# Retimed emission of the second head group's softmax and value products in the attention layers

A Trainium2 kernel in Tile, reviewed for correctness before it was run.

## The reference

~~~python
import math
import jax, jax.numpy as jnp
from jax import lax
import numpy as np
D_MODEL = 1024
BATCH = 1
SEQ = 256
DEPTH = 4
N_MIXERS = 3
N_RET = (DEPTH + 2) // 3
N_MOBA = (DEPTH + 1) // 3
N_DIFF = DEPTH // 3
RET_HEADS = 4
RET_DK = D_MODEL // RET_HEADS
RET_DV = 2 * RET_DK
RET_CHUNK = 128
ROPE_BASE = 10000.0
ATTN_HEADS = 16
HEAD_DIM = D_MODEL // ATTN_HEADS
MOBA_BLOCK = 256
MOBA_TOPK = 3
MOBA_Q_CHUNK = 16
DIFF_HEADS = ATTN_HEADS // 2
DIFF_V_DIM = 2 * HEAD_DIM
ATTN_Q_BLOCK = 128
REL_BUCKETS = 32
REL_MAX_EXACT = REL_BUCKETS // 2
REL_MAX_DISTANCE = 1024
D_FF = 4 * D_MODEL
EPS = 1e-6
NEG = -1e30
kernel_name = "hybrid_retention_moba_diffattn_trunk"
def _rmsnorm(x, w):
    xf = x.astype(jnp.float32)
    y = xf * lax.rsqrt(jnp.mean(xf * xf, axis=-1, keepdims=True) + EPS)
    return y.astype(x.dtype) * w
def _rel_bucket(dist):
    n = jnp.maximum(dist, 0)
    nf = jnp.maximum(n, 1).astype(jnp.float32)
    large = REL_MAX_EXACT + (jnp.log(nf / REL_MAX_EXACT) / math.log(REL_MAX_DISTANCE / REL_MAX_EXACT)
                             * (REL_BUCKETS - REL_MAX_EXACT)).astype(jnp.int32)
    large = jnp.minimum(large, REL_BUCKETS - 1)
    return jnp.where(n < REL_MAX_EXACT, n, large)
def _rotary(x):
    S, d = x.shape[2], x.shape[3]
    inv_freq = ROPE_BASE ** (-jnp.arange(0, d, 2, dtype=jnp.float32) / d)
    ang = jnp.arange(S, dtype=jnp.float32)[:, None] * inv_freq[None, :]
    cos, sin = jnp.cos(ang), jnp.sin(ang)
    x1, x2 = x[..., : d // 2], x[..., d // 2:]
    return jnp.concatenate([x1 * cos - x2 * sin, x1 * sin + x2 * cos], axis=-1)
def _squared_relu_mlp(h, w_up, w_down):
    u = jax.nn.relu(h @ w_up)
    return (u * u) @ w_down
def _retention_mixer(h, w_in, w_out):
    B, S, _ = h.shape
    H, dk, dv, C = RET_HEADS, RET_DK, RET_DV, RET_CHUNK
    N = S // C
    proj = (h @ w_in).astype(jnp.float32)
    q, k, v, g = jnp.split(proj, [H * dk, 2 * H * dk, 2 * H * dk + H * dv], axis=-1)
    q = _rotary(q.reshape(B, S, H, dk).transpose(0, 2, 1, 3))
    k = _rotary(k.reshape(B, S, H, dk).transpose(0, 2, 1, 3)) * (dk ** -0.5)
    v = v.reshape(B, S, H, dv).transpose(0, 2, 1, 3)
    log_gamma = jnp.log(1.0 - 2.0 ** (-5.0 - jnp.arange(H, dtype=jnp.float32)))
    pos = jnp.arange(C, dtype=jnp.float32)
    rel = pos[:, None] - pos[None, :]
    inner_decay = jnp.where(rel >= 0, jnp.exp(jnp.maximum(rel, 0.0)[None] * log_gamma[:, None, None]), 0.0)
    qc = q.reshape(B, H, N, C, dk)
    kc = k.reshape(B, H, N, C, dk)
    vc = v.reshape(B, H, N, C, dv)
    s_in = jnp.einsum('bhnid,bhnjd->bhnij', qc, kc) * inner_decay[:, None]
    inner = jnp.einsum('bhnij,bhnjv->bhniv', s_in, vc)
    q_dec = qc * jnp.exp((pos + 1.0)[None, :] * log_gamma[:, None])[:, None, :, None]
    k_dec = kc * jnp.exp((C - 1.0 - pos)[None, :] * log_gamma[:, None])[:, None, :, None]
    chunk_decay = jnp.exp(C * log_gamma)[:, None, None]
    def step(state, xs):
        qn, kn, vn = xs
        out = jnp.einsum('bhid,bhdv->bhiv', qn, state)
        state = state * chunk_decay + jnp.einsum('bhjd,bhjv->bhdv', kn, vn)
        return state, out
    xs = (jnp.moveaxis(q_dec, 2, 0), jnp.moveaxis(k_dec, 2, 0), jnp.moveaxis(vc, 2, 0))
    _, cross = lax.scan(step, jnp.zeros((B, H, dk, dv), jnp.float32), xs)
    o = (inner + jnp.moveaxis(cross, 0, 2)).reshape(B, H, S, dv)
    o = o * lax.rsqrt(jnp.mean(o * o, axis=-1, keepdims=True) + EPS)
    o = o.transpose(0, 2, 1, 3).reshape(B, S, H * dv)
    return ((jax.nn.silu(g) * o) @ w_out).astype(h.dtype)
def _moba_mixer(h, w_in, q_norm_w, k_norm_w, w_out, rel_bias):
    B, S, _ = h.shape
    H, d, BS, QC = ATTN_HEADS, HEAD_DIM, MOBA_BLOCK, MOBA_Q_CHUNK
    proj = h @ w_in
    q, k, v = jnp.split(proj, 3, axis=-1)
    q = _rmsnorm(q.reshape(B, S, H, d), q_norm_w).transpose(0, 2, 1, 3).astype(jnp.float32) * (d ** -0.5)
    k = _rmsnorm(k.reshape(B, S, H, d), k_norm_w).transpose(0, 2, 1, 3).astype(jnp.float32)
    v = v.reshape(B, S, H, d).transpose(0, 2, 1, 3)
    NB = -(-S // BS)
    pad = NB * BS - S
    k_pad = jnp.pad(k, ((0, 0), (0, 0), (0, pad), (0, 0)))
    v_pad = jnp.pad(v, ((0, 0), (0, 0), (0, pad), (0, 0)))
    kb = k_pad.reshape(B, H, NB, BS, d)
    vb = v_pad.reshape(B, H, NB, BS, d)
    k_mean = kb.mean(axis=3)
    topk = min(MOBA_TOPK, NB)
    bias_t = rel_bias.T.astype(jnp.float32)
    head_idx = jnp.arange(H)[None, :, None, None, None]
    in_block = jnp.arange(BS)
    gather = jax.vmap(jax.vmap(lambda blocks, ix: blocks[ix]))
    def chunk(c):
        t0 = c * QC
        b = t0 // BS
        t = t0 + jnp.arange(QC)
        qc = lax.dynamic_slice_in_dim(q, t0, QC, axis=2)
        gate = jnp.einsum('bhqd,bhnd->bhqn', qc, k_mean)
        gate = jnp.where(jnp.arange(NB) < b, gate, NEG)
        _, idx = lax.top_k(gate, topk)
        valid = idx < b
        k_sel = gather(kb, idx)
        v_sel = gather(vb, idx)
        s_sel = jnp.einsum('bhqd,bhqkjd->bhqkj', qc, k_sel)
        kpos = idx[..., None] * BS + in_block
        s_sel = s_sel + bias_t[head_idx, _rel_bucket(t[:, None, None] - kpos)]
        s_sel = jnp.where(valid[..., None], s_sel, NEG)
        k_own = lax.dynamic_slice_in_dim(k_pad, b * BS, BS, axis=2)
        v_own = lax.dynamic_slice_in_dim(v_pad, b * BS, BS, axis=2)
        dist = t[:, None] - (b * BS + in_block)[None, :]
        s_own = jnp.einsum('bhqd,bhjd->bhqj', qc, k_own) + bias_t[:, _rel_bucket(dist)]
        s_own = jnp.where(dist >= 0, s_own, NEG)
        scores = jnp.concatenate([s_sel.reshape(B, H, QC, topk * BS), s_own], axis=-1)
        p = jax.nn.softmax(scores, axis=-1)
        p_sel = p[..., : topk * BS].reshape(B, H, QC, topk, BS)
        p_own = p[..., topk * BS:]
        return (jnp.einsum('bhqkj,bhqkjd->bhqd', p_sel, v_sel)
                + jnp.einsum('bhqj,bhjd->bhqd', p_own, v_own))
    outs = lax.map(chunk, jnp.arange(S // QC))
    o = outs.transpose(1, 2, 0, 3, 4).reshape(B, H, S, d).transpose(0, 2, 1, 3).reshape(B, S, H * d)
    return (o @ w_out).astype(h.dtype)
def _diff_mixer(h, w_in, q_norm_w, k_norm_w, lambdas, subln_w, w_out, rel_bias, lambda_init):
    B, S, _ = h.shape
    H2, d, QB = 2 * DIFF_HEADS, HEAD_DIM, ATTN_Q_BLOCK
    proj = h @ w_in
    q, k, v = jnp.split(proj, 3, axis=-1)
    q = _rmsnorm(q.reshape(B, S, H2, d), q_norm_w).transpose(0, 2, 1, 3).astype(jnp.float32) * (d ** -0.5)
    k = _rmsnorm(k.reshape(B, S, H2, d), k_norm_w).transpose(0, 2, 1, 3).astype(jnp.float32)
    v = v.reshape(B, S, DIFF_HEADS, DIFF_V_DIM).transpose(0, 2, 1, 3)
    lam = lambdas.astype(jnp.float32)
    lambda_full = jnp.exp(jnp.sum(lam[0] * lam[1])) - jnp.exp(jnp.sum(lam[2] * lam[3])) + lambda_init
    bias_t = rel_bias.T.astype(jnp.float32)
    kpos = jnp.arange(S)
    def block(c):
        t0 = c * QB
        t = t0 + jnp.arange(QB)
        qb = lax.dynamic_slice_in_dim(q, t0, QB, axis=2)
        dist = t[:, None] - kpos[None, :]
        s = jnp.einsum('bhqd,bhkd->bhqk', qb, k) + bias_t[:, _rel_bucket(dist)]
        s = jnp.where(dist >= 0, s, NEG)
        p = jax.nn.softmax(s, axis=-1).reshape(B, DIFF_HEADS, 2, QB, S)
        attn = p[:, :, 0] - lambda_full * p[:, :, 1]
        return jnp.einsum('bhqk,bhkv->bhqv', attn, v)
    outs = lax.map(block, jnp.arange(S // QB))
    o = outs.transpose(1, 2, 0, 3, 4).reshape(B, DIFF_HEADS, S, DIFF_V_DIM)
    o = _rmsnorm(o, subln_w) * (1.0 - lambda_init)
    o = o.transpose(0, 2, 1, 3).reshape(B, S, DIFF_HEADS * DIFF_V_DIM)
    return (o @ w_out).astype(h.dtype)
def setup_inputs(seed: int = 0) -> dict:
    key = jax.random.key(seed)
    ks = jax.random.split(key, 18)
    def nrm(k, shape, scale):
        return jax.random.normal(k, shape, jnp.float32) * scale
    D = D_MODEL
    ret_in = 2 * RET_HEADS * RET_DK + 2 * RET_HEADS * RET_DV
    return {
        "x": nrm(ks[0], (BATCH, SEQ, D), 1.0),
        "rel_bias": nrm(ks[1], (REL_BUCKETS, ATTN_HEADS), 0.5),
        "norm1": 1.0 + nrm(ks[2], (DEPTH, D), 0.02),
        "norm2": 1.0 + nrm(ks[3], (DEPTH, D), 0.02),
        "w_up": nrm(ks[4], (DEPTH, D, D_FF), D ** -0.5),
        "w_down": nrm(ks[5], (DEPTH, D_FF, D), D_FF ** -0.5),
        "ret_w_in": nrm(ks[6], (N_RET, D, ret_in), D ** -0.5),
        "ret_w_out": nrm(ks[7], (N_RET, RET_HEADS * RET_DV, D), (RET_HEADS * RET_DV) ** -0.5),
        "moba_w_in": nrm(ks[8], (N_MOBA, D, 3 * ATTN_HEADS * HEAD_DIM), D ** -0.5),
        "moba_q_norm": 1.0 + nrm(ks[9], (N_MOBA, HEAD_DIM), 0.02),
        "moba_k_norm": 1.0 + nrm(ks[10], (N_MOBA, HEAD_DIM), 0.02),
        "moba_w_out": nrm(ks[11], (N_MOBA, ATTN_HEADS * HEAD_DIM, D), (ATTN_HEADS * HEAD_DIM) ** -0.5),
        "diff_w_in": nrm(ks[12], (N_DIFF, D, 3 * ATTN_HEADS * HEAD_DIM), D ** -0.5),
        "diff_q_norm": 1.0 + nrm(ks[13], (N_DIFF, HEAD_DIM), 0.02),
        "diff_k_norm": 1.0 + nrm(ks[14], (N_DIFF, HEAD_DIM), 0.02),
        "diff_lambda": nrm(ks[15], (N_DIFF, 4, HEAD_DIM), 0.1),
        "diff_subln": 1.0 + nrm(ks[16], (N_DIFF, DIFF_V_DIM), 0.02),
        "diff_w_out": nrm(ks[17], (N_DIFF, DIFF_HEADS * DIFF_V_DIM, D), (DIFF_HEADS * DIFF_V_DIM) ** -0.5),
    }
def reference(x, rel_bias, norm1, norm2, w_up, w_down, ret_w_in, ret_w_out,
              moba_w_in, moba_q_norm, moba_k_norm, moba_w_out,
              diff_w_in, diff_q_norm, diff_k_norm, diff_lambda, diff_subln, diff_w_out):
    for i in range(DEPTH):
        kind, j = i % N_MIXERS, i // N_MIXERS
        h = _rmsnorm(x, norm1[i])
        if kind == 0:
            m = _retention_mixer(h, ret_w_in[j], ret_w_out[j])
        elif kind == 1:
            m = _moba_mixer(h, moba_w_in[j], moba_q_norm[j], moba_k_norm[j], moba_w_out[j], rel_bias)
        else:
            lambda_init = 0.8 - 0.6 * math.exp(-0.3 * i)
            m = _diff_mixer(h, diff_w_in[j], diff_q_norm[j], diff_k_norm[j], diff_lambda[j],
                            diff_subln[j], diff_w_out[j], rel_bias, lambda_init)
        x = x + m
        x = x + _squared_relu_mlp(_rmsnorm(x, norm2[i]), w_up[i], w_down[i])
    return x
_drawn_inputs = setup_inputs
def setup_inputs(seed=0):
    import zlib
    import numpy as np
    out = dict(_drawn_inputs(seed))
    spreads = {}
    factors = {'moba_q_norm': 8.0,
     'moba_k_norm': 8.0,
     'diff_q_norm': 8.0,
     'diff_k_norm': 8.0,
     'diff_subln': 8.0}
    for name, (base, spread) in spreads.items():
        noise = np.random.default_rng([zlib.crc32(name.encode()), seed]).standard_normal(out[name].shape)
        drawn = base * np.exp(spread * noise) if base else spread * noise
        out[name] = __import__('jax').numpy.asarray(drawn.astype(out[name].dtype))
    for name, factor in factors.items():
        out[name] = (out[name] * factor).astype(out[name].dtype)
    return out
~~~

## The kernel before

This version read memory that it had not written, or went out of bounds:

~~~text
RuntimeError: Attempt to read data for sbuf tensor oh_6346 (id: 835) accessed memory that's potentially conflicting with
  - oh_3551 (line 461, id: 467)
~~~

~~~python
import math
from contextlib import ExitStack
import numpy as np
import concourse.bass as bass
import concourse.tile as tile
from concourse import mybir
from concourse._compat import with_exitstack
F32 = mybir.dt.float32
F32R = mybir.dt.float32r
I32 = mybir.dt.int32
AF = mybir.ActivationFunctionType
OP = mybir.AluOpType
AX = mybir.AxisListType
P = 128
S = 256
D = 1024
DEPTH = 4
DFF = 4096
KC = D // P
RH, RDK, RDV = 4, 256, 512
AH, HD = 16, 64
NB_REL = 32
EPS = 1e-6
NEG = -1e30
GL = 384
ROWS = 96
@with_exitstack
def trunk(ctx, tc, x_in, rel_bias, norm1, norm2, w_up, w_down, ret_w_in, ret_w_out,
          moba_w_in, moba_q_norm, moba_k_norm, moba_w_out,
          diff_w_in, diff_q_norm, diff_k_norm, diff_lambda, diff_subln, diff_w_out,
          c_ident, c_rd, c_bucket, c_mask, out):
    nc = tc.nc
    PE, ACT, DVE, POOL = nc.tensor, nc.scalar, nc.vector, nc.gpsimd
    PSUM = bass.MemoryType.PSUM
    const = ctx.enter_context(tc.tile_pool(name="const", bufs=1))
    wp = ctx.enter_context(tc.tile_pool(name="wp", bufs=1))
    mp = ctx.enter_context(tc.tile_pool(name="mp", bufs=1))
    pm = ctx.enter_context(tc.tile_pool(name="pm", bufs=4, space=PSUM))
    pa = ctx.enter_context(tc.tile_pool(name="pa", bufs=4, space=PSUM))
    dram = ctx.enter_context(tc.tile_pool(name="dram", bufs=1, space=bass.MemoryType.DRAM))
    ctx.enter_context(tc.manual_schedule())
    NRAW, NPC, LA = 3, 6, 5
    def mm_bank(name):
        return pm.tile([P, 512], F32, tag="mm", name=name)
    def aux_bank(name):
        return pa.tile([P, 512], F32, tag="aux", name=name)
    pending = []
    clock = [0, 0]
    def later(n, fn, *a):
        clock[1] += 1
        pending.append((clock[0] + n, clock[1], fn, a))
    def run_due():
        while True:
            due = sorted(p for p in pending if p[0] <= clock[0])
            if not due:
                return
            p = due[0]
            pending.remove(p)
            p[2](*p[3])
    def tick():
        clock[0] += 1
        run_due()
    specs = []
    def ap2(w, off, dims):
        return bass.AP(tensor=w.tensor, offset=w.offset + off, ap=dims)
    def spec_a(w, base, pitch, c0):
        specs.append((ap2(w, base + c0, [[pitch, P], [P * pitch, 8], [1, 256]]), 8, 256))
    def spec_b(w, base, pitch, c0):
        for kh in range(2):
            specs.append((ap2(w, base + kh * 512 * pitch + c0,
                              [[pitch, P], [P * pitch, 4], [1, 512]]), 4, 512))
    def spec_o(w, base, r0):
        specs.append((ap2(w, base + r0 * D, [[D, P], [P * D, 2], [1, D]]), 2, D))
    def spec_mlp(l):
        def up(s):
            spec_a(w_up, l * D * DFF, DFF, s * 256)
        def down(s):
            spec_o(w_down, l * DFF * D, s * 256)
        up(0)
        for s in range(16):
            if s + 1 < 16:
                up(s + 1)
            down(s)
    for l in range(DEPTH):
        j = l // 3
        if l % 3 == 0:
            pitch, base = 6144, j * D * 6144
            for h in range(RH):
                spec_a(ret_w_in, base, pitch, h * 256)
                spec_a(ret_w_in, base, pitch, 1024 + h * 256)
                spec_b(ret_w_in, base, pitch, 2048 + h * 512)
                spec_b(ret_w_in, base, pitch, 4096 + h * 512)
            for s in range(8):
                spec_o(ret_w_out, j * 2048 * D, s * 256)
        else:
            wi, wo = (moba_w_in, moba_w_out) if l % 3 == 1 else (diff_w_in, diff_w_out)
            for c in (0, 1024, 512, 1536, 2048, 2560):
                spec_b(wi, j * D * 3072, 3072, c)
            for s in range(4):
                spec_o(wo, j * D * D, s * 256)
        spec_mlp(l)
    raws, pieces = {}, {}
    nxt = [0, 0, 0]
    def load_raw():
        i = nxt[0]
        if i >= len(specs):
            return
        nxt[0] += 1
        src, a, b = specs[i]
        raws[i] = wp.tile([P, a, b], F32, tag="raw", name="raw", bufs=NRAW)
        nc.sync.dma_start(raws[i], src)
    def split_piece():
        i = nxt[1]
        r = i // 2
        if r >= len(specs):
            return
        nxt[1] += 1
        _, a, b = specs[r]
        half = raws[r][:, (i % 2) * (a // 2):(i % 2 + 1) * (a // 2), :]
        hi = wp.tile([P, a // 2, b], F32R, tag="hi", name="whi", bufs=NPC)
        lo = wp.tile([P, a // 2, b], F32R, tag="lo", name="wlo", bufs=NPC)
        ACT.activation(hi, half, AF.Copy)
        DVE.tensor_tensor(lo, half, hi.bitcast(F32), op=OP.subtract)
        pieces[i] = (hi, lo)
        if i % 2 == 1:
            load_raw()
    def advance():
        while nxt[1] <= nxt[2] + LA and nxt[1] // 2 < len(specs):
            split_piece()
    def take():
        p = pieces.pop(nxt[2])
        nxt[2] += 1
        return p
    ident = const.tile([P, P], F32, name="ident")
    rows = mp.tile([HD, P], F32, tag="t2k", name="rows", bufs=4)
    X = const.tile([P, 2, D], F32, name="X")
    xf = x_in.rearrange("b s d -> (b s) d")
    ACT.dma_start(ident, c_ident)
    nc.sync.dma_start(X[:, 0, 0:512], xf[0:P, 0:512])
    ACT.dma_start(rows[0:32, :], norm1.rearrange("l (c p) -> (l c) p", p=P))
    nc.sync.dma_start(X[:, 1, 0:512], xf[P:S, 0:512])
    ACT.dma_start(rows[32:64, :], norm2.rearrange("l (c p) -> (l c) p", p=P))
    load_raw()
    for t in range(2):
        nc.sync.dma_start(X[:, t, 512:D], xf[t * P:(t + 1) * P, 512:D])
    for _ in range(1, NRAW):
        load_raw()
    rb = const.tile([NB_REL, AH], F32, name="rb")
    POOL.dma_start(rb, rel_bias)
    rows2 = mp.tile([8, P], F32, tag="t2k", name="rows2", bufs=4)
    POOL.memset(rows2, 0.0)
    for i, w in enumerate((moba_q_norm, moba_k_norm, diff_q_norm, diff_k_norm)):
        for g in range(2):
            POOL.dma_start(rows2[i:i + 1, g * HD:(g + 1) * HD], w)
    POOL.dma_start(rows2[4:5, :], diff_subln)
    W = const.tile([P, HD + 8], F32, name="W")
    wps = aux_bank("wps")
    PE.transpose(wps[:, :HD], rows, ident[:HD, :HD])
    DVE.tensor_copy(W[:, :HD], wps[:, :HD])
    qsc = const.tile([P, 4], F32, name="qsc")
    lam_init = 0.8 - 0.6 * math.exp(-0.3 * 2)
    def head_weights():
        wps2 = aux_bank("wps2")
        PE.transpose(wps2[:, :8], rows2, ident[:8, :8])
        DVE.tensor_copy(W[:, HD:HD + 8], wps2[:, :8])
        DVE.tensor_scalar(qsc[:, 0:1], W[:, 64:65], HD ** -0.5, None, op0=OP.mult)
        DVE.tensor_scalar(qsc[:, 1:2], W[:, 66:67], HD ** -0.5, None, op0=OP.mult)
        DVE.tensor_scalar(qsc[:, 2:3], W[:, 68:69], 1.0 - lam_init, None, op0=OP.mult)
    def wn(l, which, k):
        c = 32 * which + l * KC + k
        return W[:, c:c + 1]
    def small(name, shape):
        return mp.tile(shape, F32, tag="sm_" + name, name=name, bufs=3)
    def rsqrt(y, v, name, eng):
        t = small(name + "_t", list(v.shape))
        eng.tensor_scalar(y.bitcast(I32), v.bitcast(I32), -0.5, 1597463007.0, op0=OP.mult, op1=OP.add)
        for _ in range(3):
            eng.tensor_tensor(t, y, y, op=OP.mult)
            if eng is DVE:
                eng.scalar_tensor_tensor(t, t, -0.5, v, op0=OP.mult, op1=OP.mult)
                eng.scalar_tensor_tensor(y, t, 1.5, y, op0=OP.add, op1=OP.mult)
            else:
                eng.tensor_tensor(t, t, v, op=OP.mult)
                eng.tensor_scalar(t, t, -0.5, 1.5, op0=OP.mult, op1=OP.add)
                eng.tensor_tensor(y, t, y, op=OP.mult)
    junk = const.tile([P, D], mybir.dt.bfloat16, name="junk")
    st = {}
    def norm_new():
        st["hi"] = mp.tile([P, KC, S], F32R, tag="xhi", name="xhi")
        st["lo"] = mp.tile([P, KC, S], F32R, tag="xlo", name="xlo")
    def norm_quarter(l, which, c, t):
        tt = slice(t * P, (t + 1) * P)
        for pair in range(2):
            ps = aux_bank("xt")
            for i in range(2):
                k = c * 4 + pair * 2 + i
                PE.transpose(ps[:, i * P:(i + 1) * P], X[:, t, k * P:(k + 1) * P], ident)
            for i in range(2):
                k = c * 4 + pair * 2 + i
                ACT.activation(st["hi"][:, k, tt], ps[:, i * P:(i + 1) * P], AF.Copy, scale=wn(l, which, k))
            for i in range(2):
                k = c * 4 + pair * 2 + i
                DVE.scalar_tensor_tensor(st["lo"][:, k, tt], ps[:, i * P:(i + 1) * P], wn(l, which, k),
                                         st["hi"][:, k, tt].bitcast(F32), op0=OP.mult, op1=OP.subtract)
    def rms(which):
        ss = small("ss", [P, 2])
        for t in range(2):
            ACT.activation(junk, X[:, t, :], AF.Square, accum_out=ss[:, t:t + 1])
        me = small("me", [P, 2])
        POOL.tensor_scalar(me, ss, 1.0 / D, EPS, op0=OP.mult, op1=OP.add)
        st["me"] = me
        r2 = small("r2", [P, 2])
        DVE.reciprocal(r2, me)
        st["r2"] = r2
        if which == 0:
            r = small("r", [P, 2])
            rsqrt(r, me, "r", POOL)
            st["r"] = r
    def passes(ps, ah, al, bh, bl, first, last):
        PE.matmul(ps, lhsT=ah, rhs=bh, start=first, stop=False, skip_group_check=True)
        PE.matmul(ps, lhsT=ah, rhs=bl, start=False, stop=False, skip_group_check=True)
        PE.matmul(ps, lhsT=al, rhs=bh, start=False, stop=last, skip_group_check=True)
    def mm_a(ps, half, first_of_phase=False):
        if not first_of_phase:
            advance()
        hi, lo = take()
        for m in range(2):
            for kk in range(4):
                k = half * 4 + kk
                passes(ps[:, m * S:(m + 1) * S], hi[:, kk, m * P:(m + 1) * P], lo[:, kk, m * P:(m + 1) * P],
                       st["hi"][:, k, :], st["lo"][:, k, :],
                       half == 0 and m == 0 and kk == 0, half == 1 and m == 1 and kk == 3)
                if first_of_phase and m == 0 and kk == 1:
                    tick()
        tick()
    def mm_b(pst, q, first_of_phase=False):
        if not first_of_phase:
            advance()
        hi, lo = take()
        for kk in range(2):
            k = q * 2 + kk
            for t in range(2):
                tt = slice(t * P, (t + 1) * P)
                passes(pst[t], st["hi"][:, k, tt], st["lo"][:, k, tt], hi[:, kk, :], lo[:, kk, :],
                       q == 0 and kk == 0, q == 3 and kk == 1)
            if first_of_phase and kk == 0:
                tick()
    QUARTERS = ((0, 0), (0, 1), (1, 0), (1, 1))
    def acc_new():
        st["acc"] = {q: mm_bank("acc") for q in QUARTERS}
    def mm_o(q, piece, src, first, last):
        c, t = q
        hi, lo = piece
        uh, ul = src
        tt = slice(t * P, (t + 1) * P)
        cc = slice(c * 512, (c + 1) * 512)
        passes(st["acc"][q], uh[:, tt], ul[:, tt], hi[:, 0, cc], lo[:, 0, cc], first, last)
    def out_piece(src, first):
        advance()
        pc = take()
        for q in QUARTERS:
            mm_o(q, pc, src, first, False)
        tick()
    def finish(srcs, r2, nxt_norm):
        pcs = [take() for _ in srcs]
        if nxt_norm is not None:
            norm_new()
        for q in QUARTERS:
            for i, (pc, src) in enumerate(zip(pcs, srcs)):
                mm_o(q, pc, src, False, i == len(srcs) - 1)
            c, t = q
            xs = X[:, t, c * 512:(c + 1) * 512]
            ps = st["acc"][q]
            if r2 is None:
                DVE.tensor_tensor(xs, ps, xs, op=OP.add)
            else:
                DVE.scalar_tensor_tensor(xs, ps, r2[:, t:t + 1], xs, op0=OP.mult, op1=OP.add)
            if nxt_norm is None:
                nc.sync.dma_start(out.rearrange("b s d -> (b s) d")[t * P:(t + 1) * P, c * 512:(c + 1) * 512], xs)
            else:
                later(2, norm_quarter, nxt_norm[0], nxt_norm[1], c, t)
            tick()
        if nxt_norm is not None:
            later(3, rms, nxt_norm[1])
    def mlp(l):
        U = {}
        def act_u(s, ps):
            u = mp.tile([P, 512], F32, tag="t2k", name="u", bufs=4)
            ACT.activation(u, ps, AF.Relu)
            DVE.scalar_tensor_tensor(u, ps, 0.0, u, op0=OP.max, op1=OP.mult)
            uu = mp.tile([P, 4, S], F32R, tag="p4k", name="uu", bufs=6)
            uh, ul = uu[:, 0:2, :], uu[:, 2:4, :]
            uf = u.rearrange("p (m s) -> p m s", m=2)
            ACT.activation(uh, uf, AF.Copy)
            DVE.tensor_tensor(ul, uf, uh.bitcast(F32), op=OP.subtract)
            U[s] = [(uh[:, m, :], ul[:, m, :]) for m in range(2)]
        def up(s):
            ps = aux_bank("up")
            mm_a(ps, 0, s == 0)
            mm_a(ps, 1)
            act_u(s, ps)
        up(0)
        acc = False
        for s in range(16):
            if s + 1 < 16:
                up(s + 1)
            if not acc:
                acc_new()
                acc = True
            if s < 14:
                for m in range(2):
                    out_piece(U[s][m], s == 0 and m == 0)
                del U[s]
            elif s == 14:
                out_piece(U[s][0], False)
            else:
                finish([U[14][1]] + U[15], st["r2"], (l + 1, 0) if l + 1 < DEPTH else None)
    def retention(l):
        OT = {}
        kd = mp.tile([P, 8, S], F32, tag="kd", name="kd")
        ACT.dma_start(kd[:, 0:6, :], c_rd.rearrange("a p s -> p a s"))
        cos_b = kd[:, 0:1, :].to_broadcast([P, 2, S])
        sin_b = kd[:, 1:2, :].to_broadcast([P, 2, S])
        def rotary(ps, dst):
            v = ps.rearrange("p (m s) -> p m s", m=2)
            a = mp.tile([P, 2, S], F32, tag="t2k", name="ra", bufs=4)
            b = mp.tile([P, 2, S], F32, tag="t2k", name="rb_", bufs=4)
            DVE.tensor_tensor(a, v, cos_b, op=OP.mult)
            DVE.tensor_tensor(b, v, sin_b, op=OP.mult)
            DVE.tensor_tensor(dst[:, 0, :], a[:, 0, :], b[:, 1, :], op=OP.subtract)
            DVE.tensor_tensor(dst[:, 1, :], b[:, 0, :], a[:, 1, :], op=OP.add)
        def scores(h, e):
            ps = aux_bank("s")
            qk = e["qk"]
            for jt, (o, n) in enumerate(((0, S), (P, P))):
                c0 = jt * S
                for c in range(2):
                    PE.matmul(ps[:, c0:c0 + n], lhsT=qk[:, 2 + c, jt * P:(jt + 1) * P],
                              rhs=qk[:, c, o:S], start=c == 0, stop=c == 1)
            s = mp.tile([P, GL], F32, tag="pe", name="s", bufs=9)
            for jt, n in ((0, S), (1, P)):
                c0 = jt * S
                DVE.scalar_tensor_tensor(s[:, c0:c0 + n], ps[:, c0:c0 + n], st["r2"][:, jt:jt + 1],
                                         kd[:, 2 + h, :n], op0=OP.mult, op1=OP.mult)
            e["s"] = s
        def av(h, e):
            s, v = e["s"], e["v"]
            o = [aux_bank("o") for _ in range(2)]
            PE.matmul(o[0], lhsT=s[:, 0:P], rhs=v[:, 0, :], start=True, stop=True)
            PE.matmul(o[1], lhsT=s[:, P:S], rhs=v[:, 0, :], start=True, stop=False)
            PE.matmul(o[1], lhsT=s[:, S:GL], rhs=v[:, 1, :], start=False, stop=True)
            so = small("so", [P, 2])
            for t in range(2):
                ACT.activation(junk[:, :512], o[t], AF.Square, accum_out=so[:, t:t + 1])
            m = small("om", [P, 2])
            POOL.tensor_tensor(m, so, st["r2"], op=OP.mult)
            POOL.tensor_scalar(m, m, 1.0 / RDV, EPS, op0=OP.mult, op1=OP.add)
            f = small("of", [P, 2])
            rsqrt(f, m, "of", POOL)
            POOL.tensor_tensor(f, f, st["r"], op=OP.mult)
            e["o"], e["f"] = o, f
        def gate(h, e, pst):
            g = mp.tile([P, 2, 512], F32, tag="p4k", name="g", bufs=6)
            for t in range(2):
                r = st["r"][:, t:t + 1]
                ACT.activation(g[:, t, :], pst[t], AF.Sigmoid, scale=r)
                DVE.scalar_tensor_tensor(g[:, t, :], pst[t], r, g[:, t, :], op0=OP.mult, op1=OP.mult)
            e["g"] = g
        def gated(h, e, t):
            go = mp.tile([P, 512], F32, tag="t2k", name="go", bufs=4)
            DVE.scalar_tensor_tensor(go, e["o"][t], e["f"][:, t:t + 1], e["g"][:, t, :],
                                     op0=OP.mult, op1=OP.mult)
            e["go", t] = go
        def to_feat(h, e, t):
            if h not in OT:
                OT[h] = (mp.tile([P, 4, S], F32R, tag="ot%d" % h, name="oh"),
                         mp.tile([P, 4, S], F32R, tag="ol%d" % h, name="ol"))
            ps = aux_bank("oT")
            for i in range(4):
                PE.transpose(ps[:, i * P:(i + 1) * P], e["go", t][:, i * P:(i + 1) * P], ident)
            v = ps.rearrange("p (i s) -> p i s", i=4)
            hi = OT[h][0][:, :, t * P:(t + 1) * P]
            lo = OT[h][1][:, :, t * P:(t + 1) * P]
            ACT.activation(hi, v, AF.Copy)
            DVE.tensor_tensor(lo, v, hi.bitcast(F32), op=OP.subtract)
        for h in range(RH):
            e = {}
            qk = mp.tile([P, 4, S], F32, tag="p4k", name="qk", bufs=6)
            e["qk"] = qk
            for w in range(2):
                ps = aux_bank("qk")
                mm_a(ps, 0, h == 0 and w == 0)
                mm_a(ps, 1)
                rotary(ps, qk[:, 2 * w:2 * w + 2, :])
            later(2, scores, h, e)
            for w in range(2):
                pst = [mm_bank("vg") for _ in range(2)]
                for q in range(4):
                    mm_b(pst, q)
                    tick()
                if w == 0:
                    v = mp.tile([P, 2, 512], F32, tag="p4k", name="v", bufs=6)
                    for t in range(2):
                        ACT.activation(v[:, t, :], pst[t], AF.Copy)
                    e["v"] = v
                    later(1, av, h, e)
                else:
                    gate(h, e, pst)
                    for t in range(2):
                        gated(h, e, t)
                        later(2, to_feat, h, e, t)
        acc_new()
        for c in range(13):
            h, i = divmod(c, 4)
            out_piece((OT[h][0][:, i, :], OT[h][1][:, i, :]), c == 0)
        finish([(OT[3][0][:, i, :], OT[3][1][:, i, :]) for i in (1, 2, 3)], None, (l, 1))
    BT = {}
    def build_bias():
        g = dram.tile([AH, GL], F32, name="gd")
        bk = mp.tile([NB_REL, GL], F32, tag="pe", name="bk", bufs=9)
        POOL.dma_start(bk, c_bucket)
        msk = mp.tile([AH, GL], F32, tag="pe", name="msk", bufs=9)
        POOL.dma_start(msk, bass.AP(tensor=c_mask.tensor, offset=c_mask.offset, ap=[[0, AH], [1, GL]]))
        ps = aux_bank("gps")
        PE.matmul(ps[:AH, :GL], lhsT=rb, rhs=bk, start=True, stop=True)
        gs = mp.tile([AH, GL], F32, tag="pe", name="gs", bufs=9)
        DVE.tensor_tensor(gs, ps[:AH, :GL], msk, op=OP.add)
        POOL.dma_start(g, gs)
        for b in range(4):
            BT[b] = mp.tile([P, 4, S], F32, tag="ot%d" % b if b < 2 else "ol%d" % (b - 2), name="bt")
            POOL.dma_start(BT[b], bass.AP(tensor=g.tensor, offset=g.offset + b * 4 * GL,
                                          ap=[[1, P], [GL, 4], [1, S]]))
    def lambda_full():
        lam = mp.tile([P, 4, HD], F32, tag="pe", name="lam", bufs=9)
        POOL.dma_start(lam, bass.AP(tensor=diff_lambda.tensor, offset=diff_lambda.offset,
                                    ap=[[0, P], [HD, 4], [1, HD]]))
        d = small("ld", [P, 2])
        for i in range(2):
            DVE.scalar_tensor_tensor(junk[:, :HD], lam[:, 2 * i, :], 1.0, lam[:, 2 * i + 1, :],
                                     op0=OP.mult, op1=OP.mult, accum_out=d[:, i:i + 1])
        ACT.activation(d, d, AF.Exp)
        nl = const.tile([P, 1], F32, name="nl")
        DVE.tensor_tensor(nl, d[:, 1:2], d[:, 0:1], op=OP.subtract)
        DVE.tensor_scalar(nl, nl, -lam_init, None, op0=OP.add)
        st["nl"] = nl
    def attention(l):
        diff = l % 3 == 2
        if not BT:
            build_bias()
        QT = [mp.tile([P, 4, S], F32, tag="p4k", name="qT", bufs=6) for _ in range(2)]
        KZ = {}
        if "kz" not in st:
            st["kz"] = mp.tile([P, 4, 2, S], F32, tag="kd", name="kz")
            POOL.memset(st["kz"][0:HD, :, 1, :], 0.0)
            POOL.memset(st["kz"][HD:P, :, 0, :], 0.0)
        KZ[0] = KZ[1] = st["kz"]
        t0 = clock[0]
        def at(tk, fn, *a):
            later(max(t0 + 1 + tk - clock[0], 0), fn, *a)
        V = [mp.tile([P, D], F32, tag="p4k", name="vt", bufs=6) for _ in range(2)]
        OT = [(mp.tile([P, 4, S], F32R, tag="ot%d" % (2 + b), name="oh"),
               mp.tile([P, 4, S], F32R, tag="ol%d" % (2 + b), name="ol")) for b in range(2)]
        if diff:
            lambda_full()
        qs = qsc[:, 1:2] if diff else qsc[:, 0:1]
        ks = W[:, 67:68] if diff else W[:, 65:66]
        PT, SM = {}, {}
        SM0, AV0 = (13, 20), (20, 24)
        def qk_norm(b, isk, pst):
            ss = small("qss", [P, 2, 8])
            m = small("qm", [P, 2, 8])
            em = small("qem", [P, 2])
            POOL.tensor_scalar(em, st["me"], EPS, None, op0=OP.mult)
            for t in range(2):
                sq = mp.tile([P, 512], F32, tag="t2k", name="sq", bufs=4)
                ACT.activation(sq, pst[t], AF.Square)
                DVE.tensor_reduce(ss[:, t, :], sq.rearrange("p (h d) -> p h d", d=HD), axis=AX.X, op=OP.add)
            for t in range(2):
                DVE.tensor_scalar(m[:, t, :], ss[:, t, :], 1.0 / HD, em[:, t:t + 1], op0=OP.mult, op1=OP.add)
            later(0 if isk else 1, qk_scale, b, isk, pst, m)
        def qk_scale(b, isk, pst, m):
            f = small("qf", [P, 2, 8])
            rsqrt(f, m, "qf", DVE if isk else POOL)
            qn = []
            for t in range(2):
                o = mp.tile([P, 512], F32, tag="t2k", name="qn", bufs=4)
                DVE.tensor_tensor(o.rearrange("p (h d) -> p h d", d=HD),
                                  pst[t].rearrange("p (h d) -> p h d", d=HD),
                                  f[:, t, :].unsqueeze(2).to_broadcast([P, 8, HD]), op=OP.mult)
                qn.append(o)
            later(3 if isk else 4, qk_t, b, isk, qn)
        def qk_t(b, isk, qn):
            for t in range(2):
                ps = aux_bank("qkT")
                for i in range(4):
                    PE.transpose(ps[:, i * P:(i + 1) * P], qn[t][:, i * P:(i + 1) * P], ident)
                v = ps.rearrange("p (i s) -> p i s", i=4)
                tt = slice(t * P, (t + 1) * P)
                if isk:
                    ACT.activation(KZ[b][0:HD, :, 0, tt], v[0:HD], AF.Copy, scale=ks[0:HD])
                    DVE.tensor_scalar(KZ[b][HD:P, :, 1, tt], v[HD:P], ks[HD:P], None, op0=OP.mult)
                else:
                    ACT.activation(QT[b][:, :, tt], v, AF.Copy, scale=qs)
            if isk:
                for i in range(4):
                    at(SM0[b] + i, softmax, b, i)
        def softmax(b, i):
            p = b * 4 + i
            nm = small("nm", [P, 2, 2])
            sm = mp.tile([P, 2, 2], F32, tag="smx", name="sm", bufs=12)
            ee = mp.tile([P, 2 * GL], F32, tag="pe", name="e", bufs=9)
            E = [ee[:, 0:S].rearrange("p (h k) -> p h k", h=2), ee[:, S:].rearrange("p (h k) -> p h k", h=2)]
            for qt in range(2):
                n = (qt + 1) * P
                ps = aux_bank("sc").rearrange("p (h k) -> p h k", h=2)
                PE.matmul(ps[:, :, :n], lhsT=QT[b][:, i, qt * P:(qt + 1) * P], rhs=KZ[b][:, i, :, :n],
                          start=True, stop=True)
                e = E[qt]
                for hh in range(2):
                    h = 2 * p + hh
                    DVE.tensor_tensor_reduce(e[:, hh, :], ps[:, hh, :n], BT[h // 4][:, h % 4, n - 1::-1],
                                             -1.0, 3e38, OP.add, OP.min, accum_out=nm[:, qt, hh:hh + 1])
                    ACT.activation(e[:, hh, :], e[:, hh, :], AF.Exp, bias=nm[:, qt, hh:hh + 1], scale=-1.0,
                                   accum_out=sm[:, qt, hh:hh + 1])
            SM[p] = sm
            later(1, probs, p, E, sm)
        def probs(p, E, sm):
            rs = small("rs", [P, 2, 2])
            DVE.reciprocal(rs, sm)
            if diff:
                c = small("dc", [P, 2])
                DVE.scalar_tensor_tensor(c, sm[:, :, 0], st["nl"], rs[:, :, 1], op0=OP.mult, op1=OP.mult)
                for qt in range(2):
                    DVE.scalar_tensor_tensor(E[qt][:, 0, :], E[qt][:, 1, :], c[:, qt:qt + 1], E[qt][:, 0, :],
                                             op0=OP.mult, op1=OP.add)
            else:
                for qt in range(2):
                    for hh in range(2):
                        DVE.tensor_scalar(E[qt][:, hh, :], E[qt][:, hh, :], rs[:, qt, hh:hh + 1], None, op0=OP.mult)
            later(2, probs_t, p, E)
        def probs_t(p, E):
            PT[p] = []
            pp = mp.tile([P, 2, GL], F32, tag="pe", name="pT", bufs=9)
            for hh in range(1 if diff else 2):
                ps = aux_bank("pT")
                PE.transpose(ps[:, 0:P], E[0][:, hh, :], ident)
                PE.transpose(ps[:, P:S], E[1][:, hh, 0:P], ident)
                PE.transpose(ps[:, S:GL], E[1][:, hh, P:S], ident)
                s = pp[:, hh, :]
                if hh == 0:
                    ACT.activation(s, ps[:, :GL], AF.Copy)
                else:
                    DVE.tensor_copy(s, ps[:, :GL])
                PT[p].append(s)
            if not diff:
                at(AV0[p // 4] + p % 4, av_moba, p)
            elif p % 4 == 3:
                at(AV0[p // 4], av_diff, p // 4)
        def av_moba(p):
            ps = aux_bank("oT")
            for kt in range(2):
                for hh in range(2):
                    c0 = (2 * p + hh) * HD
                    PE.matmul(ps[hh * HD:(hh + 1) * HD, kt * P:S], lhsT=V[kt][:, c0:c0 + HD],
                              rhs=PT[p][hh][:, kt * S:kt * P + S], start=kt == 0, stop=kt == 1,
                              skip_group_check=True)
            b, i = divmod(p, 4)
            hi, lo = OT[b][0][:, i, :], OT[b][1][:, i, :]
            ACT.activation(hi, ps[:, :S], AF.Copy)
            DVE.tensor_tensor(lo, ps[:, :S], hi.bitcast(F32), op=OP.subtract)
        def av_diff(b):
            so = small("so", [P, 4, 2])
            sums = small("s1", [P, 4, 2])
            banks = []
            for i in range(4):
                p = b * 4 + i
                if i % 2 == 0:
                    banks.append(aux_bank("od").rearrange("p (i q v) -> p i q v", i=2, q=2))
                ps = banks[-1][:, i % 2]
                s = PT[p][0]
                vs = slice(p * P, (p + 1) * P)
                PE.matmul(ps[:, 0], lhsT=s[:, 0:P], rhs=V[0][:, vs], start=True, stop=True)
                PE.matmul(ps[:, 1], lhsT=s[:, P:S], rhs=V[0][:, vs], start=True, stop=False)
                PE.matmul(ps[:, 1], lhsT=s[:, S:GL], rhs=V[1][:, vs], start=False, stop=True)
                for qt in range(2):
                    ACT.activation(junk[:, :P], ps[:, qt], AF.Square, accum_out=so[:, i, qt:qt + 1])
                POOL.tensor_copy(sums[:, i, :], SM[p][:, :, 0])
            m = small("om", [P, 4, 2])
            POOL.tensor_tensor(m, sums, sums, op=OP.mult)
            POOL.tensor_scalar(m, m, EPS, None, op0=OP.mult)
            POOL.tensor_scalar(so, so, 1.0 / P, None, op0=OP.mult)
            POOL.tensor_tensor(m, m, so, op=OP.add)
            f = small("of", [P, 4, 2])
            rsqrt(f, m, "of", POOL)
            later(2, od_scale, b, banks, f)
        def od_scale(b, banks, f):
            for i in range(4):
                on = mp.tile([P, 2, P], F32, tag="on", name="on", bufs=4)
                for qt in range(2):
                    DVE.tensor_scalar(on[:, qt, :], banks[i // 2][:, i % 2, qt], f[:, i, qt:qt + 1], None, op0=OP.mult)
                later(1 + i // 2, od_t, b * 4 + i, on)
        def od_t(p, on):
            ps = aux_bank("oT")
            for qt in range(2):
                PE.transpose(ps[:, qt * P:(qt + 1) * P], on[:, qt, :], ident)
            b, i = divmod(p, 4)
            hi, lo = OT[b][0][:, i, :], OT[b][1][:, i, :]
            ACT.activation(hi, ps[:, :S], AF.Copy, scale=qsc[:, 2:3])
            DVE.scalar_tensor_tensor(lo, ps[:, :S], qsc[:, 2:3], hi.bitcast(F32), op0=OP.mult, op1=OP.subtract)
        for idx, (kind, b) in enumerate(((0, 0), (1, 0), (0, 1), (1, 1), (2, 0), (2, 1))):
            pst = [mm_bank("qkv") for _ in range(2)]
            for q in range(4):
                mm_b(pst, q, idx == 0 and q == 0)
                if q < 3:
                    tick()
            if kind < 2:
                qk_norm(b, kind, pst)
            else:
                for t in range(2):
                    ACT.activation(V[t][:, b * 512:(b + 1) * 512], pst[t], AF.Copy, scale=st["r"][:, t:t + 1])
            tick()
        acc_new()
        srcs = [(OT[c // 4][0][:, c % 4, :], OT[c // 4][1][:, c % 4, :]) for c in range(8)]
        for c in range(5):
            out_piece(srcs[c], c == 0)
        finish(srcs[5:], None, (l, 1))
    norm_new()
    for c in range(2):
        for t in range(2):
            norm_quarter(0, 0, c, t)
        split_piece()
    later(3, rms, 0)
    later(10, head_weights)
    for l in range(DEPTH):
        if l % 3 == 0:
            retention(l)
        else:
            attention(l)
        mlp(l)
    assert not pending and not pieces, (pending, pieces)
_INS = ["x", "rel_bias", "norm1", "norm2", "w_up", "w_down", "ret_w_in", "ret_w_out",
        "moba_w_in", "moba_q_norm", "moba_k_norm", "moba_w_out",
        "diff_w_in", "diff_q_norm", "diff_k_norm", "diff_lambda", "diff_subln", "diff_w_out"]
def _consts():
    f = np.float32
    ident = np.eye(P, dtype=f)
    inv = f(10000.0) ** (-np.arange(0, RDK, 2, dtype=f) / f(RDK))
    ang = (np.arange(S, dtype=f)[None, :] * inv[:, None]).astype(f)
    rot = np.stack([np.cos(ang), np.sin(ang)]).astype(f)
    rel = np.arange(S)[None, :] - np.arange(P)[:, None]
    lg = np.log(f(1.0) - f(2.0) ** (f(-5.0) - np.arange(RH, dtype=f))).astype(np.float64)
    decay = np.where(rel[None] >= 0, np.exp(np.maximum(rel, 0)[None] * lg[:, None, None]), 0.0) * RDK ** -0.5
    dist = np.arange(GL) - 127
    n = np.maximum(dist, 0)
    nf = np.maximum(n, 1).astype(f)
    large = 16 + (np.log(nf / f(16)) / f(math.log(64.0)) * f(16)).astype(np.int32)
    bkt = np.where(n < 16, n, np.minimum(large, NB_REL - 1))
    onehot = ((np.arange(NB_REL)[:, None] == bkt[None]) & (dist >= 0)[None]).astype(f)
    mask = np.where(dist >= 0, 0.0, NEG).astype(f)[None]
    return {"c_ident": ident, "c_rd": np.concatenate([rot, decay.astype(f)]), "c_bucket": onehot, "c_mask": mask}
def kernel(**inputs):
    import concourse.bacc as _bacc
    from concourse.bass_utils import run_bass_kernel_spmd as _run
    nc = _bacc.Bacc("TRN2", target_bir_lowering=False, num_devices=1)
    arrays, args = {}, []
    given = [(n, inputs[n]) for n in _INS] + list(_consts().items())
    for name, a in given:
        a = np.ascontiguousarray(a)
        arrays[f"in_{name}_dram"] = a
        args.append(nc.dram_tensor(f"in_{name}_dram", a.shape, mybir.dt.from_np(a.dtype), kind="ExternalInput").ap())
    args.append(nc.dram_tensor("out_0_dram", (1, S, D), F32, kind="ExternalOutput").ap())
    with tile.TileContext(nc) as tc:
        trunk(tc, *args)
    r = _run(nc, [arrays], core_ids=[0])
    return r.results[0]["out_0_dram"]
~~~

## The change

The trunk emits its instructions in a hand-made order: projection steps advance a clock, and softmax, transpose and value-product stages are queued against that clock with `later` and `at`. This edit issues the softmaxes of the second group of head pairs two per tick instead of one. It also gives the differential layer its own start tick for that group's value product. The aim is that every transposed output slice has been emitted before the output projection that consumes it, with PE work still interleaved.

~~~diff
--- before.py
+++ after.py
@@ -464,9 +464,9 @@
             lambda_full()
         qs = qsc[:, 1:2] if diff else qsc[:, 0:1]
         ks = W[:, 67:68] if diff else W[:, 65:66]
         PT, SM = {}, {}
-        SM0, AV0 = (13, 20), (20, 24)
+        SM0, AV0 = (13, 20), (20, 25 if diff else 24)
         def qk_norm(b, isk, pst):
             ss = small("qss", [P, 2, 8])
             m = small("qm", [P, 2, 8])
             em = small("qem", [P, 2])
@@ -502,9 +502,9 @@
                 else:
                     ACT.activation(QT[b][:, :, tt], v, AF.Copy, scale=qs)
             if isk:
                 for i in range(4):
-                    at(SM0[b] + i, softmax, b, i)
+                    at(SM0[b] + (i // 2 if b else i), softmax, b, i)
         def softmax(b, i):
             p = b * 4 + i
             nm = small("nm", [P, 2, 2])
             sm = mp.tile([P, 2, 2], F32, tag="smx", name="sm", bufs=12)
~~~

## The check

The check is the build for the chip, then a run in the instruction-level simulator with its race detector on. The run must end, and the outputs must be finite and agree with the reference within bounds. The ways it can end:

A. it passes
B. a data race: two accesses to the same memory (SBUF, PSUM or DRAM) that nothing orders, a PSUM bank conflict among them
C. a semaphore race: a wait that different increments can meet, or an increment or clear that is not ordered with a wait and can change what the wait sees
D. deadlock or hang: instructions wait on each other for ever, whether the build finds the cycle, the simulator stops, or the run times out
E. NaN or inf turns up in an output or on the way
F. wrong values: finite, but they differ from the reference by more than the check allows
G. a read of memory that was never written or still holds another tile's data, or an access out of bounds
H. the build refuses the kernel: no space, an operand or instruction that the hardware rules do not allow, or a check of the builder such as low-precision accumulation
I. the chip stops the program with an error

## The review, before the run

The order of emission is the program order, so the first question is whether every `out_piece` and `finish` comes after the writer of its operand. Ticks below are relative to `t0`.

**Clock.** The projection loop makes five ticks for idx 0 (one inside `mm_b`) and four for each of the other five, so it ends at 25. `out_piece(srcs[c])` for c = 0..4 is emitted at 25..29. `finish(srcs[5:])` starts at 30.

**Old fault.** Group 1's K transpose runs at 20.
- Softmaxes at 21..24 put the last `probs` at 25, the last `probs_t` at 27 and `av_diff(1)` at 27.
- `od_scale` then ran at 29 and `od_t(4)` at 30.
- c = 4 read `OT[1]` at 29, one tick early. That matches the reported `oh` tile still holding the previous attention layer's `oh`.

**Differential layer now.**
- Softmaxes run at 21, 21, 22, 22; `probs` at 22, 22, 23, 23; `probs_t` at 24, 24, 25, 25.
- `at(25, av_diff, 1)` is due at 26. `od_scale` follows at 28, `od_t(4)` and `od_t(5)` at 29, `od_t(6)` and `od_t(7)` at 30.
- The tick that reaches 29 runs before c = 4 is emitted, and the tick that reaches 30 runs before `finish`. All eight slices are written first, with no slack.
- Group 0: `av_diff(0)` at 21, `od_scale` at 23, `od_t` at 24 and 25. c = 0 is emitted after tick 25, so this is safe.

**MoBA layer now.** `av_moba(4..7)` runs at 25..28, after `probs_t` at 24, 24, 25, 25. It is ahead of c = 4 at 29.

**Operands of the earlier softmaxes.** `QT[1]` is written at 17 and the shared `kz` at 20. The last group 0 softmax is emitted at 17, before `kz` is overwritten. V group 1 is copied at 24, before `av_moba(4)` at 25 or `av_diff(1)` at 26.

**Slots.**
- `pe` (9): the peak is about six live tiles, for instance `pp2`, `pp3` and four score tiles in MoBA at 22. In the differential layer, four `pp` plus two score tiles are live at 21.
- `aux` (4): `av_diff` holds two banks until `od_scale`. Softmaxes at 22 use one `sc` bank at a time, so three are live. The old order also ran more than two `sc` banks past the held `od` banks and built, so slots come from a free pool.
- `smx` (12): at most eight. `on` (4): four from `od_scale`, released by `od_t` before the next group. `sm_nm`, `sm_rs` and `sm_dc` live inside one call; `of` lives two ticks.
- `mm` (4): `pst` of idx 5 is read out at 24, so `acc_new` finds all four banks free.

**PSUM groups.** In `av_diff` each accumulation closes before the next `start=True` in that bank. In `av_moba` the two open groups lie in different quadrants, and the Trainium skill's PSUM page makes the has-written bits separate per bank and quadrant.

**Numerics.** The differential weight carries a factor s0, and `sums*sums*EPS` compensates for it in the sub-norm. The reversed `BT` slice gives index n-1-k, which is the right distance. With S = 256 there is one MoBA block, so it reduces to causal attention. Logits are large because the norm weights are scaled by 8, but the projections use three-pass hi/lo products and the scores use fp32.

**Code beyond the old stop.** Apart from the final store to `out`, MLP 2, retention 3 and MLP 3 reuse code that already ran. `kd` takes over `kz`'s slot, and retention's `ot`/`ol` tiles take over `BT`'s slots, each after its last use in layer 2. The queue still empties, so the closing assert holds.

**Least trusted place.** The zero-slack hand-over `od_t(4)` to c = 4, and `od_t(6)`/`od_t(7)` to `finish`. The count closes on both. The remaining doubt is the values after layer 2, which the old run never reached.

Chances: A 86%, B 2%, C 1%, D 2%, E 1%, F 4%, G 3%, H 1%, I 0%.

Forecast: A

## The result

The version passed the check.

## Why

The failure printed for the earlier version was an order-of-emission fault, and the new order closes it. The message names `oh_3551 (line 461, ...)`. The first hunk starts at line 464 with `lambda_full()`, so line 461 is attention's own `name="oh"` line. By the count below, the read tile is the differential layer's `oh`, and its bytes still belonged to the MoBA layer's tile, because nothing had written it yet.

**The clock decides it.** Relative to `t0`, the projection loop makes five ticks for idx 0 (one inside `mm_b`) and four for each of the other five, 25 in all. `out_piece(srcs[c])` is emitted at 25..29 and `finish(srcs[5:], None, (l, 1))` starts at 30. Group 1's K transpose runs at 20 and queues the softmaxes.

- Before, the softmaxes ran at 21..24 and the last `probs_t` at 27. `av_diff(1)` followed at 27, `od_scale` at 29, and `od_t` at 30, 30, 31, 31. Slice 4 was read at 29, and `finish` at 30 would have read slices 6 and 7 before their writers too.
- Now `at(SM0[b] + (i // 2 if b else i), softmax, b, i)` gives 21, 21, 22, 22. The last `probs_t` is at 25, `av_diff(1)` at 26, `od_scale` at 28, and `od_t` at 29, 29, 30, 30. `tick()` runs due work before the next `out_piece`, so slices 4 and 5 are written before c = 4 is emitted. Slices 6 and 7 are written by the tick that ends c = 4, before `finish`.

Once the write comes first in code order, Tile generates the semaphore from writer to reader. A tick is a place in the code and not a time, so zero ticks of slack is still a full ordering.

**The two edited lines are not equal.** The softmax spacing is the repair. With the old spacing, 25 in `AV0` would change nothing, since `av_diff(1)` was already held back to 27 by the last `probs_t`. With the new spacing and 24 kept, `av_diff(1)` would run at 25 and the last `od_t` at 29, one tick earlier. This is counted from the code; neither half alone was run.

**Slots.** Two softmaxes in one tick raise the number of live `pe` tiles to six of nine by the count. In the differential layer, softmaxes 4 and 5 are queued before `av_diff(0)` at 21, so four `pp` and two score tiles are live together. For `aux`, `av_diff(0)` holds two banks from 21 to 23 while softmaxes 6 and 7 take four `sc` banks in turn from the other two. The old order also took four `sc` banks in that span. The pass shows that no slot wait closed into a cycle.

**MoBA.** The packing applies there too. `probs_t` at 24, 24, 25, 25 precedes `av_moba` at 25..28, and that precedes c = 4 at 29. MoBA was already in order with the old spacing, which fits the message pointing at the later layer.

**Small slips that would break it.** `AV0[1]` of 26 would move `od_t` to 30 and 31, and c = 4 would again read an unwritten tile. So would one tick fewer in the projection loop, or one more in the delay of `od_scale` (not run).

The evidence does not settle what the new spacing does to run time, nor how close the outputs lie to the check's bounds.

## On a chip

The order rests on semaphores that Tile derives from the code, so chip timing alone should not reopen the fault; this rests on the code, and no chip run is shown. What stays open includes numerics: the Trainium skill's ScalarE page reports `exp` off by up to 165 ULP, measured over [1,2) on trn2, and nothing shown says how the float32r three-pass products compare on silicon with the simulator.

## The review in hindsight

The forecast was right. The deciding step was the tick count: "The tick that reaches 29 runs before c = 4 is emitted, and the tick that reaches 30 runs before `finish`." The same count reproduced the earlier failure, with `od_t(4)` at 30 against a read at 29, so the model of the clock was tested against a known result before it was trusted.

Two things were thinner than they could be. The review did not separate the two edits: it never noted that the `AV0` line has no effect under the old spacing and gives back a tick under the new one. It also named only c = 4 as the old early read, while slices 6 and 7 in `finish` were early as well; it did check those two in the new order.

The remark that the remaining doubt was "the values after layer 2, which the old run never reached" was fair. The pass closes it for the simulator.

## What to carry to other kernels

When a kernel emits its instructions from a queue of delayed calls, count the emission tick of the last writer and the first reader of every slice that is read, and apply the same count to the earlier failing version to test the model. Zero slack in emission order is no fault by itself where the framework derives the semaphores from code order, but one tick the other way can read an unwritten or stale tile. When an edit changes several constants, work out which of them binds, and recount live slots wherever work is packed more densely.
